# A change to a kernel

A Trainium2 kernel in raw Bass. Each change is traced through the code before it is run; then its result is given, and at the end why.

## The inputs

From the reference program:

~~~python
D_MODEL = 1024
BATCH = 1
SEQ = 256
DEPTH = 2
D_SSD = D_MODEL
SSD_HEADDIM = 64
SSD_HEADS = D_SSD // SSD_HEADDIM
SSD_GROUPS = 4
HEADS_PER_GROUP = SSD_HEADS // SSD_GROUPS
SSD_STATE = 128
CHUNK = 128
CONV_WIDTH = 3
CONV_XBC = D_SSD + 2 * SSD_GROUPS * SSD_STATE
D_SC = D_MODEL
SC_GROUPS = 16
D_MIX = D_SSD + D_SC
D_FF = ((8 * D_MODEL // 3 + 255) // 256) * 256
RMS_EPS = 1e-5
DT_MIN = 1e-3
DT_MAX = 1e-1
IN_COLS = D_SSD + CONV_XBC + 2 * SSD_HEADS + 3 * D_SC
SPLIT_POINTS = (D_SSD,
                D_SSD + CONV_XBC,
                D_SSD + CONV_XBC + SSD_HEADS,
                D_SSD + CONV_XBC + 2 * SSD_HEADS,
                D_SSD + CONV_XBC + 2 * SSD_HEADS + D_SC,
                D_SSD + CONV_XBC + 2 * SSD_HEADS + 2 * D_SC)
_first_inputs = first_inputs
_narrow_inputs = first_inputs
HEAD_DIM = 64
POOL_WIDTH = D_MODEL // 4
POOL_WINDOWS = (2, 4, 8, 16)
N_POOL_GROUPS = len(POOL_WINDOWS)
CONV_WIDTH_2 = (3 * D_MODEL) // 8
TOP_K = 2
def setup_inputs(seed=0):
    out = dict(first_inputs(seed))
    for name, value in second_inputs(seed + 1).items():
        if name != "x":
            out[name + "_2"] = value
    return out
def setup_inputs(seed=0):
    import zlib
    import numpy as np
    out = dict(_drawn_inputs(seed))
    spreads = {}
    factors = {'ada_b_2': 8.0,
     'mix_norm_g_2': 8.0,
     'ffn_norm_g_2': 8.0,
     'pool_w_2': 4.392,
     'pool_scale_2': 8.0,
     'conv_w_2': 6.397,
     'conv_b_2': 64.0,
     'conv_ln_g_2': 51.566,
     'conv_ln_b_2': 64.0,
     'sgu_ln_g_2': 8.0,
     'sgu_ln_b_2': 8.0,
     'sgu_w_2': 2.691,
     'sgu_b_2': 8.0,
     'ffn_w_gate_2': 2.953,
     'ffn_w_up_2': 2.68,
     'ffn_w_down_2': 2.701,
     'router_w_2': 4.314,
     'router_b_2': 59.905,
     'moe_w_gate_2': 4.295,
     'moe_w_up_2': 3.96,
     'moe_w_down_2': 3.96}
    for name, (base, spread) in spreads.items():
        noise = np.random.default_rng([zlib.crc32(name.encode()), seed]).standard_normal(out[name].shape)
        drawn = base * np.exp(spread * noise) if base else spread * noise
        out[name] = __import__('jax').numpy.asarray(drawn.astype(out[name].dtype))
    for name, factor in factors.items():
        out[name] = (out[name] * factor).astype(out[name].dtype)
    return out
~~~

## The kernel

This version passes the check below. Parts that the changes do not touch are left out, as marked.

~~~python
from contextlib import ExitStack
import numpy as np
import concourse.bass as bass
from concourse import mybir
F32, F32R = mybir.dt.float32, mybir.dt.float32r
ACT, ALU = mybir.ActivationFunctionType, mybir.AluOpType
AX = mybir.AxisListType
P = 128
T = 256
D = 1024
KB = D // P
DEPTH = 2
HALF = T // 2
HEADS = 16
XBC = 16
NFF = 2816 // P
NEXP = 8
NFE = 3584 // P
GW = 512
GROUPS = NFE * P // GW
GU = 12 * GROUPS
CAP = P
MORE = 3
TAPS = 31
PE_TAPS = 14
CB = 3
UW = KB * P
SLOTS = 6
PAIRS = SLOTS // 2
LEAD = 4
DEEP = 2 * SLOTS
DPAIRS = DEEP // 2
ADA = DEPTH * 48
WINDOWS = 3
WIN = ADA // WINDOWS
ASLOTS = 4
DENSE = DEPTH * (48 + 16 + 3 * NFF) + DEPTH * (14 + 8) + 3 * NFF
UNITS = DENSE + NEXP * GU
EPS1, EPS2 = 1e-5, 1e-6
COLS = {}
def _columns():
    at = 0
    def add(name, width):
        nonlocal at
        COLS[name] = (at, width)
        at += width
    add("ones", P)
    add("eps", 2)
    for l in range(DEPTH):
        for name, width in (("norm1", 8), ("norm2", 8), ("xw", 3 * XBC), ("xb", XBC), ("sw", 3 * 8),
                            ("gn", 8), ("skip", 8), ("fw", 3 * 2 * NFF), ("fb", 2 * NFF),
                            ("dtb", 32), ("alog", 32), ("wdt", KB * 32)):
            add(f"{name}{l}", width)
        for name, width in (("mixg", 8), ("ffng", 8), ("pscale", 2), ("cw", CB * TAPS), ("cb", CB),
                            ("clg", CB), ("clb", CB), ("slg", CB), ("slb", CB),
                            ("pw", 2 * P), ("sguw", 6 * P), ("sgub", CB * P)):
            add(f"{name}{l}", width)
    for name, width in (("adab", ADA), ("final1", 8), ("final2", 8), ("rw", 64), ("rb", 8), ("ident", P),
                        ("triu", P), ("tril", P), ("rcount", 2 * T), ("before", 64),
                        ("iota", P), ("offset", 16)):
        add(name, width)
    return at
NCOLS = _columns()
EARLY = COLS["sw0"][0]
def build(nc, w_hbm, ada_hbm, cond_hbm, x_hbm, par_hbm, out_hbm):
    with ExitStack() as ctx:
        def sb(name, shape, dt=F32):
            return ctx.enter_context(nc.sbuf_tensor(name, shape, dt))
        def sem(name):
            return ctx.enter_context(nc.semaphore(name))
        par = sb("par", [P, NCOLS])
        raw = sb("raw", [P, SLOTS, UW])
        whi = sb("whi", [P, SLOTS, UW], F32R)
        wlo = sb("wlo", [P, SLOTS, UW], F32R)
        h = sb("h", [P, KB, T])
        nhi = sb("nhi", [P, KB, T], F32R)
        nlo = sb("nlo", [P, KB, T], F32R)
        mhi = sb("mhi", [P, 2 * KB, T], F32R)
        mlo = sb("mlo", [P, 2 * KB, T], F32R)
        area = sb("area", [P, 24, T])
        work = sb("work", [P, 15, T])
        ring = sb("ring", [P, 7, T])
        mod = sb("mod", [P, ADA])
        modg = sb("modg", [P, 4, KB])
        cond = sb("cond", [P, D])
        sml = sb("sml", [P, 12, 64])
        tokF = sb("tokF", [P, 2, 32])
        itab = sb("itab", [P, 16], mybir.dt.int32)
        rows = sb("rows", [P, 2, T])
        row1, rstd = rows[:, 0, :], rows[:, 1, :]
        rowF = rows[0:HEADS, :, :]
        token = sb("token", [P, 1])
        bank = [ctx.enter_context(nc.psum_tensor(f"bank{b}", [P, 2, T], F32)) for b in range(8)]
        def cols(name):
            a, width = COLS[name]
            return par[:, a:a + width]
        def col(name, k=0, width=1):
            a = COLS[name][0] + k
            return par[:, a:a + width]
        def spreader(rows, k):
            a = COLS["ident"][0] + k
            return par[0:rows, a:a + 1].to_broadcast([rows, P])
        def halves(a, n):
            return a.rearrange("p a t -> p (a t)").rearrange("p (k t) -> p k t", k=n)
        xs, Bt, Ct, nf = area[:, 0:8, :], area[:, 8:12, :], area[:, 12:16, :], area[:, 16:24, :]
# ... lines 106 to 120 left out
        short_c, short_p, short_q, short_m = ring[:, 2, :], ring[:, 3, :], ring[:, 4, :], ring[:, 5:7, :]
        PADW = T + 32
        flat = area[:, 0:11, :].rearrange("p a t -> p (a t)")
        glu = flat[:, 0:CB * PADW].rearrange("p (b t) -> p b t", b=CB)
        pl = flat[:, CB * PADW:(CB + 6) * PADW].rearrange("p (b t) -> p b t", b=6)
        cv, pmix = area[:, 11:14, :], area[:, 14:16, :]
        diag = [halves(a[:, 0:PE_TAPS // 2, :], PE_TAPS) for a in (nf, ring, nf)]
        vtok = work[:, 0:3, :].rearrange("p a t -> p (a t)").rearrange("p (c x) -> p c x", c=2)
        gated, sq3, sgate, nmean, vv = (work[:, 3:6, :], work[:, 6:9, :], work[:, 9:11, :],
                                        work[:, 11, :], work[:, 12:15, :])
        s = {}
        for name in """par_in late_in x_in cond_in cond_ready ada_used hi_ready lo_ready unit_done bank_done psum_free
                h_ready sq_ready ssq_ready root_ready n_ready nhi_ready nlo_ready fin_ready
                flin_ready silu_ready hid_ready ahi_ready alo_ready
                xlin_ready xbc_ready dt_ready dtv_ready dta_ready a_ready cum_ready cumv_ready
                score_ready s6_ready bc_ready clamp_ready xtp_ready xtok_ready dec_ready prod_ready y_ready y1_ready
                shortc_ready scq_ready mhi_ready mlo_ready zs_ready ysq_ready gssq_ready groot_ready gy_ready
                gate_ready sum_ready cen_ready csq_ready cssq_ready croot_ready cn_ready
                cs_ready vn_ready vtp_ready vtok_ready smix_ready diff_ready diag_ready taps_ready taps_added pool_ready poolv_ready
                logit_ready rsub_ready rexp_ready sel_ready count_ready tab_ready xt_ready xth_ready
                xtl_ready place_ready xg_ready xgh_ready xgl_ready wpt_ready wptv_ready ht_ready
                yg_ready ys_ready hadd_ready
                out_stored""".split():
            s[name] = sem(name)
        loaded = [sem(f"loaded{k}") for k in range(PAIRS)]
# ... lines 146 to 149 left out
            def __init__(self, u, n, j, i=0):
                self.cu, self.cn, self.cj, self.i = u, n, j, i
                self.u, self.n, self.j = u + 6 * i, n + 4 * i, j + 2 * i
                self.slot, self.bank, self.par = u % SLOTS, bank[4 + n % 4], j % 2
            def ahead(self, k):
                return At(self.cu + k, self.cn, self.cj, self.i)
# ... lines 156 to 165 left out
            def __init__(self, eng, name):
                self.eng, self.sem, self.n, self.i, self.step = eng, sem(name), 0, 0, 0
            def mark(self, ins):
                ins.then_inc(self.sem, 1)
                self.n += 1
            def wait(self):
                self.eng.wait_ge(self.sem, self.n + self.step * self.i)
            def link(self, ins):
                self.mark(ins)
                self.wait()
        XBC_ORDER = [8, 9, 10, 11, 12, 13, 14, 15, 0, 1, 2, 3, 4, 5, 6, 7]
# ... lines 177 to 181 left out
            def unit(kind, at, *args):
                split(at.ahead(LEAD))
                do[kind](at, *args)
            def one(kind, *args):
                nonlocal u, n
                unit(kind, At(u, n, 0), *args)
                u, n = u + 1, n + (kind != "mixdown")
# ... lines 189 to 307 left out
            def part(kind, v, i, *args):
                for k in range(4):
                    unit(kind, At(v + k, 0, 0, i), k, *args)
            def split_more(v, i):
                for k in range(LEAD, SLOTS):
                    split(At(v + k, 0, 0, i))
            def group(q, g, first):
                i, t = 14 * q + 2 * (g - 1), GROUPS * q + g
                part("e_gate", u + 8, i, t)
                if first:
                    do["banks_free"](q)
                do["e_turn"](t - 1)
                part("e_up", u + 12, i, t)
                part("e_down", u + 16, i, t - 1, first)
# ... lines 322 to 351 left out
        OPENS = (1, 3, 6)
        WINDOW_OF = {2: 0, 4: 1, 7: 2}
        DECAYS = ((0, 2, 0, 0, 0), (2, 4, 1, 1, 0), (4, 5, 0, 1, 0), (5, 6, 1, 0, HALF))
        SPLIT_BEFORE = [0, 1, 2, 3, 4, 4, 5, 6, 7, 7]
        def gain(m, k):
            if m < 5:
                return col(("norm10", "norm20", "norm11", "norm21", "final1")[m], k)
            return col("final2", k) if m == 9 else modg[:, m - 5, k:k + 1]
        def shift(m, k):
            a = 48 * ((m - 5) // 2) + 24 * ((m - 5) % 2) + k
            return mod[:, a:a + 1]
        def epsilon(eps):
            return col("eps", (EPS1, EPS2).index(eps))
        def conv_bank(b):
            return bank[(0, 3, 0)[b]][:, b // 2, :]
        def nothing(*args):
            pass
        @block.sync
        def _(sp):
            def load(k, src):
                sp.dma_start(raw[:, 2 * k:2 * k + 2, :].rearrange("p a t -> p (a t)"), src).then_inc(loaded[k], 16)
            def load_deep(k, src):
                sp.dma_start(deep[:, 2 * k:2 * k + 2, :].rearrange("p a t -> p (a t)"), src).then_inc(deep_in[k], 16)
            load(0, w_hbm[0])
            sp.dma_start(h[:, :, :].rearrange("p k t -> p (k t)"), x_hbm).then_inc(s["x_in"], 16)
            sp.dma_start(par[:, 0:EARLY], par_hbm[:, 0:EARLY]).then_inc(s["par_in"], 16)
            for k in range(1, PAIRS):
                load(k, w_hbm[k])
            sp.dma_start(par[:, EARLY:], par_hbm[:, EARLY:]).then_inc(s["late_in"], 16)
            pairs = DENSE // 2 + PAIRS
            turns = (pairs - PAIRS) // PAIRS
            with sp.Fori(0, turns) as i:
                for k in range(PAIRS):
                    src = w_hbm[PAIRS * i + (PAIRS + k)]
                    used = sp.snap(SLOTS * i + (2 * k + 2))
                    sp.wait_ge(s["lo_ready"], used)
                    load(k, src)
            for p in range(PAIRS * (turns + 1), pairs):
                sp.wait_ge(s["lo_ready"], 2 * (p - PAIRS) + 2)
                load(p % PAIRS, w_hbm[p])
            sp.wait_ge(s["tab_ready"], 1)
            passes = sp.value_load(itab[0:1, 15:16], min_val=NEXP, max_val=NEXP + MORE)
            with sp.Fori(0, passes) as q:
                own = sp.value_load(itab[0:1, bass.ds(q, 1)], min_val=0, max_val=NEXP - 1)
                following = sp.value_load(itab[0:1, bass.ds(q + 1, 1)], min_val=0, max_val=NEXP - 1)
                for k in range(PAIRS, DPAIRS):
                    src = w_hbm[own * (GU // 2) + (DENSE // 2 + k)]
                    used = sp.snap(GU * q + (DENSE - DEEP + 2 * k + 2))
                    sp.wait_ge(s["lo_ready"], used)
                    load_deep(k - PAIRS, src)
                with sp.Fori(1, GU // DEEP) as i:
                    for k in range(DPAIRS):
                        src = w_hbm[own * (GU // 2) + (DPAIRS * i + (DENSE // 2 + k))]
                        used = sp.snap(GU * q + (DEEP * i + (DENSE - DEEP + 2 * k + 2)))
                        sp.wait_ge(s["lo_ready"], used)
                        if k < PAIRS:
                            load((DENSE // 2 + k) % PAIRS, src)
                        else:
                            load_deep(k - PAIRS, src)
                for k in range(PAIRS):
                    src = w_hbm[following * (GU // 2) + (DENSE // 2 + k)]
                    used = sp.snap(GU * q + (GU + DENSE - DEEP + 2 * k + 2))
                    sp.wait_ge(s["lo_ready"], used)
                    load((DENSE // 2 + k) % PAIRS, src)
            sp.wait_ge(s["fin_ready"], KB)
            sp.dma_start(out_hbm, nf.rearrange("p k t -> p (k t)")).then_inc(s["out_stored"], 16)
            sp.wait_ge(s["out_stored"], 16)
        @block.tensor
        def _(pe):
            mm = nc.tensor.matmul
            fresh = [0]
            def three(out, slot, tile, xh, xl, start, stop):
                w = slice(tile * P, tile * P + P)
                mm(out, whi[:, slot, w], xh, start=start, stop=False, skip_group_check=True)
                mm(out, wlo[:, slot, w], xh, start=False, stop=False, skip_group_check=True)
                return mm(out, whi[:, slot, w], xl, start=False, stop=stop, skip_group_check=True)
            def up(at, *args):
                pe.wait_ge(s["lo_ready"], at.u + 1)
                if at.cn >= 4:
                    pe.wait_ge(s["psum_free"], at.n - 3)
                for k in range(KB):
                    if fresh[0]:
                        pe.wait_ge(s["nlo_ready"], KB * (fresh[0] - 1) + k + 1)
                    last = three(at.bank[:, 0, :], at.slot, k, nhi[:, k, :], nlo[:, k, :],
                                 k == 0, k == KB - 1)
                fresh[0] = 0
                last.then_inc(s["unit_done"], 1)
            def down_tiles(at, xh, xl, first, final):
                for o in range(KB):
                    last = three(bank[o // 2][:, o % 2, :], at.slot, o, xh, xl, first and o % 2 == 0, final)
                    if final and o in (1, 3, 5):
                        last.then_inc(s["bank_done"], 1)
                last.then_inc(s["unit_done"], 1)
            def mixdown(at, order, b, first, final):
                pe.wait_ge(s["lo_ready"], at.u + 1)
                pe.wait_ge(s["mlo_ready"], order + (4 if first and order >= MIX2 else 1))
                down_tiles(at, mhi[:, b, :], mlo[:, b, :], first, final)
            def down(at, first, final):
                pe.wait_ge(s["lo_ready"], at.u + 1)
                pe.wait_ge(s["alo_ready"], at.j + 1)
                down_tiles(at, ahi[:, at.par, :], alo[:, at.par, :], first, final)
            def norm(m, eps, how):
                for k in range(KB):
                    if k % 2 == 0:
                        pe.wait_ge(s["sq_ready"], 4 * m + k // 2 + 1)
                    last = mm(bank[0][:, 0, :], cols("ones"), nf[:, k, :], start=k == 0, stop=k == KB - 1)
                last.then_inc(s["ssq_ready"], 1)
                if how in ("first", "split", "shift"):
                    fresh[0] = SPLIT_BEFORE[m] + 1
            def dt(l):
                if l == 0:
                    pe.wait_ge(s["late_in"], 16)
                for c in range(2):
                    for k in range(KB):
                        last = mm(bank[0][:, 0, 32 * c:32 * c + 32], nf[:, k, HALF * c:HALF * c + HALF],
                                  col(f"wdt{l}", 32 * k, 32), start=k == 0, stop=k == KB - 1)
                last.then_inc(s["dt_ready"], 1)
            def cum(l):
                pe.wait_ge(s["a_ready"], l + 1)
                a = sml[:, 0, :].rearrange("p (c h) -> p c h", c=2)
# ... lines 472 to 484 left out
                mm(b[:, 0:HALF], a[:, 0, 16:32], tril, start=False, stop=True)
                mm(b[:, HALF:T], a[:, 1, 16:32], tril, start=True, stop=True).then_inc(s["cum_ready"], 1)
            def ssd_scores(l, j):
                g, it = j // 2, 8 * l + j
# ... lines 489 to 539 left out
            def squares(at, count, src):
                pe.wait_ge(s["csq_ready"], count)
                for b in range(CB):
                    last = mm(at.bank[:, 1, :], cols("ones"), sq3[:, b, :], start=b == 0, stop=b == CB - 1)
                last.then_inc(s["cssq_ready"], 1)
# ... lines 545 to 572 left out
            def su(at, l, b):
                up(at)
                if b < 2:
                    pe.wait_ge(s["taps_added"], CB * l + b + 2)
                    pe.wait_ge(s["diff_ready"], 2 * l + b + 1)
                    mm(bank[(3, 0)[b]][:, 0, :], col(f"pw{l}", P * b, P), pl[:, 4 + b, 16:16 + T],
                       start=True, stop=True).then_inc(s["pool_ready"], 1)
            def wide(b):
                return bank[b][:, :, :].rearrange("p a t -> p (a t)")
            def route(n):
# ... lines 583 to 601 left out
                mm(o[:, 16:24], ones, sel[:, 0:8], start=True, stop=False)
                mm(o[:, 16:24], ones, sel[:, 8:16], start=False, stop=True).then_inc(s["count_ready"], 1)
                pe.wait_ge(s["xtl_ready"], 4)
                pe.wait_ge(s["tab_ready"], 1)
            def moved(out, xh, xl, slot, w, start, stop):
                mm(out, xh, whi[:, slot, w], start=start, stop=False, skip_group_check=True)
                mm(out, xh, wlo[:, slot, w], start=False, stop=False, skip_group_check=True)
                return mm(out, xl, whi[:, slot, w], start=False, stop=stop, skip_group_check=True)
# ... lines 610 to 617 left out
            def turn_place(q):
                pe.wait_ge(s["place_ready"], 2 * q + 2)
                for c in range(2):
                    last = nc.tensor.transpose(bank[0][:, 0, HALF * c:HALF * c + HALF], wplace[:, c, :], cols("ident"))
                last.then_inc(s["wpt_ready"], 1)
                pe.wait_ge(s["xgh_ready"], q + 1)
                pe.wait_ge(s["xgl_ready"], q + 1)
            def e_hidden(at, k, b):
                pe.wait_ge(s["lo_ready"], at.u + 1)
                for kk in range(2):
                    x = 2 * k + kk
                    last = moved(wide(b), xgh[:, x, :], xgl[:, x, :], at.slot, slice(GW * kk, GW * kk + GW),
                                 x == 0, x == KB - 1)
                last.then_inc(s["unit_done"], 1)
            def e_gate(at, k, t):
                if k == 0:
                    pe.wait_ge(s["silu_ready"], 3 * NFF + t)
                e_hidden(at, k, 4)
            def e_up(at, k, t):
                if k == 0:
                    pe.wait_ge(s["hid_ready"], 2 * NFF + t)
                e_hidden(at, k, 5)
            def banks_free(q):
                pe.wait_ge(s["hadd_ready"], q + 1)
                pe.wait_ge(s["wptv_ready"], q + 1)
            def e_turn(t):
                pe.wait_ge(s["hid_ready"], t + (2 * NFF + 1))
                for b in range(4):
                    last = nc.tensor.transpose(wide(6)[:, P * b:P * b + P], eh[:, b, :], cols("ident"))
                last.then_inc(s["ht_ready"], 1)
            def e_down(at, k, t, first):
                pe.wait_ge(s["lo_ready"], at.u + 1)
                if k == 0:
                    pe.wait_ge(s["alo_ready"], t + (3 * NFF + 1))
                for b in range(2):
                    last = moved(wide(b), hth[:, k, :], htl[:, k, :], at.slot, slice(GW * b, GW * b + GW),
                                 first and k == 0, k == 3)
                last.then_inc(s["unit_done"], 1)
            def scatter(q, u):
                pe.wait_ge(s["yg_ready"], 2 * q + 2)
                for o in range(KB):
                    last = mm(bank[(2, 3, 6, 7)[o // 2]][:, o % 2, :], yg[:, o // 4, P * (o % 4):P * (o % 4) + P],
                              wplace_t, start=True, stop=True)
                last.then_inc(s["ys_ready"], 1)
# ... lines 662 to 673 left out
        def _(act):
            A, copy = nc.scalar.activation, nc.scalar.copy
            act.wait_ge(s["par_in"], 16)
            def split(at):
                src, landed, count = at.source()
                act.wait_ge(landed, count)
                if at.cu >= SLOTS:
                    act.wait_ge(s["unit_done"], at.u - (SLOTS - 1))
                copy(whi[:, at.slot, :], src).then_inc(s["hi_ready"], 1)
            def norm(m, eps, how):
                for q in range(4):
                    if m == 0:
                        act.wait_ge(s["x_in"], 16)
                    else:
                        act.wait_ge(s["h_ready"], 4 * (m - 1) + q + 1)
                    A(nf[:, 2 * q:2 * q + 2, :], h[:, 2 * q:2 * q + 2, :], ACT.Square).then_inc(s["sq_ready"], 1)
                act.wait_ge(s["ssq_ready"], m + 1)
                A(row1, bank[0][:, 0, :], ACT.Sqrt, scale=1.0 / D, bias=epsilon(eps)).then_inc(s["root_ready"], 1)
                if how in ("first", "split", "shift"):
                    for k in range(KB):
                        act.wait_ge(s["n_ready"], KB * SPLIT_BEFORE[m] + k + 1)
                        if how == "shift":
                            ins = A(nhi[:, k, :], nf[:, k, :], ACT.Identity, bias=shift(m, k))
                        else:
                            ins = copy(nhi[:, k, :], nf[:, k, :])
                        ins.then_inc(s["nhi_ready"], 1)
            def xbc(at, l, k, b):
                act.wait_ge(s["unit_done"], at.u + 1)
                if k >= 2:
                    act.wait_ge(s["xbc_ready"], 16 * l + k - 1)
                A(ring[:, k % 2, :], at.bank[:, 0, :], ACT.Identity, bias=col(f"xb{l}", b),
                  scale=col(f"xw{l}", 3 * b + 1)).then_inc(s["xlin_ready"], 1)
                if k:
                    xbc_silu(at.n, k - 1)
            def xbc_silu(done, k):
                act.wait_ge(s["psum_free"], done)
                A(area[:, XBC_ORDER[k], :], ring[:, k % 2, :], ACT.Silu).then_inc(s["xbc_ready"], 1)
            def xbc_last(n, l):
                xbc_silu(n, XBC - 1)
                if l == 0:
                    act.wait_ge(s["cond_in"], 16)
                    A(cond[:, :], cond[:, :], ACT.Silu).then_inc(s["cond_ready"], 1)
            def dt(l):
                if l == 0:
                    act.wait_ge(s["late_in"], 16)
                act.wait_ge(s["dtv_ready"], 2 * l + 1)
                A(sml[:, 3, :], sml[:, 2, :], ACT.Exp).then_inc(s["dta_ready"], 1)
                A(sml[:, 7, 0:32], cols(f"alog{l}"), ACT.Exp).then_inc(s["dta_ready"], 1)
                act.wait_ge(s["dtv_ready"], 2 * l + 2)
                A(sml[:, 5, :], sml[:, 4, :], ACT.Ln).then_inc(s["dta_ready"], 1)
            def ssd_scores(l, j):
# ... lines 725 to 740 left out
                for r in range(2):
                    act.wait_ge(s["clamp_ready"], 2 * it + r + 1)
                    A(dec[:, r, :, :], dec[:, r, :, :], ACT.Exp, scale=-1.0).then_inc(s["dec_ready"], 1)
            def sc_c(at, l, j):
                act.wait_ge(s["psum_free"], at.n)
                act.wait_ge(s["unit_done"], at.u + 1)
                copy(short_c, at.bank[:, 0, :]).then_inc(s["shortc_ready"], 1)
            def sc_v(at, l, j):
                act.wait_ge(s["psum_free"], at.n + 1)
                A(short_q, short_p, ACT.Copy, scale=col(f"sw{l}", 3 * j + 1)).then_inc(s["scq_ready"], 1)
            def sc_b(at, l, j):
                act.wait_ge(s["psum_free"], at.n + 1)
                copy(mhi[:, 8 + j, :], short_m[:, j % 2, :]).then_inc(s["mhi_ready"], 1)
            def z(at, l, j):
                act.wait_ge(s["unit_done"], at.u + 1)
                A(ring[:, j % 2, :], at.bank[:, 0, :], ACT.Silu).then_inc(s["zs_ready"], 1)
                act.wait_ge(s["psum_free"], at.n + 1)
                A(xs[:, j, :], y1[:, j, :], ACT.Square).then_inc(s["ysq_ready"], 1)
            def group_norm(at, l):
                for q in range(2):
                    act.wait_ge(s["psum_free"], at.n + q + 1)
                    A(work[:, 2 * q:2 * q + 2, :], work[:, 2 * q:2 * q + 2, :],
                      ACT.Sqrt).then_inc(s["groot_ready"], 1)
                for k in range(KB):
                    act.wait_ge(s["gy_ready"], 8 * l + k + 1)
                    copy(mhi[:, k, :], y1[:, k, :]).then_inc(s["mhi_ready"], 1)
            def f_lin(at, l, dst, b):
                act.wait_ge(s["unit_done"], at.u + 1)
                A(dst[:, at.par, :], at.bank[:, 0, :], ACT.Identity,
                  bias=par[:, bass.ds(b + COLS[f"fb{l}"][0], 1)],
                  scale=par[:, bass.ds(3 * b + (COLS[f"fw{l}"][0] + 1), 1)]).then_inc(s["flin_ready"], 1)
            def f_gate(at, l):
                f_lin(at, l, fg, at.j - NFF * l)
            def f_up(at, l):
                f_lin(at, l, fu, at.j + (NFF - NFF * l))
                act.wait_ge(s["psum_free"], at.n)
                A(fs[:, at.par, :], fg[:, at.par, :], ACT.Silu).then_inc(s["silu_ready"], 1)
            def f_hid(at, l):
                act.wait_ge(s["hid_ready"], at.j + 1)
                copy(ahi[:, at.par, :], fa[:, at.par, :]).then_inc(s["ahi_ready"], 1)
            def d_gate(at, l):
                act.wait_ge(s["unit_done"], at.u + 1)
                A(fs[:, at.par, :], at.bank[:, 0, :], ACT.Silu).then_inc(s["silu_ready"], 1)
            def d_hid(at, l):
                act.wait_ge(s["psum_free"], at.n)
                copy(ahi[:, at.par, :], fa[:, at.par, :]).then_inc(s["ahi_ready"], 1)
            def squares(at, count, src):
                for b in range(CB):
                    act.wait_ge(s["cen_ready"], CB * (count - 1) + b + 1)
                    last = A(sq3[:, b, :], src[:, b, :], ACT.Square)
                last.then_inc(s["csq_ready"], 1)
                act.wait_ge(s["cssq_ready"], count)
                A(row1, at.bank[:, 1, :], ACT.Sqrt, scale=1.0 / (CB * P), bias=epsilon(EPS2)).then_inc(s["croot_ready"], 1)
            def sv(at, l, b):
                if b == 0:
                    act.wait_ge(s["nlo_ready"], KB * (SPLIT_BEFORE[2 * DEPTH + 1 + 2 * l] + 1))
                if b < 2:
                    diagonals(l, b)
            def conv(glu_done, l, b):
                if b == 1:
                    act.wait_ge(s["taps_ready"], CB * l + 1)
                    diagonals(l, 2)
            def diagonals(l, b):
                for k in range(PE_TAPS):
                    last = A(diag[b][:, k, :], cols("ident"), ACT.Copy, scale=col(f"cw{l}", TAPS * b + TAPS - PE_TAPS + k))
                last.then_inc(s["diag_ready"], 1)
            def sgu_turn(l):
                for c in range(2):
                    act.wait_ge(s["vtp_ready"], 2 * l + c + 1)
                    copy(vtok[:, c, :], bank[1 + c][:, :, :].rearrange("p a t -> p (a t)")[:, 0:CB * P]
                         ).then_inc(s["vtok_ready"], 1)
            def cgate(at, l, b):
                act.wait_ge(s["unit_done"], at.u + 1)
                if b == 2:
                    act.wait_ge(s["psum_free"], at.n - 2)
                A(sgate[:, b % 2, :], at.bank[:, 0, :], ACT.Sigmoid).then_inc(s["gate_ready"], 1)
            def su(at, l, b):
                act.wait_ge(s["psum_free"], at.n + 1)
                copy(mhi[:, 5 + b, :], gated[:, b, :]).then_inc(s["mhi_ready"], 1)
                if b < 2:
                    act.wait_ge(s["poolv_ready"], 2 * l + b + 1)
                    copy(mhi[:, b, :], pmix[:, b, :]).then_inc(s["mhi_ready"], 1)
            def conv_norm(l):
                for b in range(CB):
                    act.wait_ge(s["cn_ready"], CB * l + b + 1)
                    A(cv[:, b, :], cv[:, b, :], ACT.Silu, bias=col(f"clb{l}", b)).then_inc(s["cs_ready"], 1)
                for b in range(CB):
                    act.wait_ge(s["cs_ready"], CB * l + b + 1)
                    copy(mhi[:, 2 + b, :], cv[:, b, :]).then_inc(s["mhi_ready"], 1)
            def wide(b):
                return bank[b][:, :, :].rearrange("p a t -> p (a t)")
            def route(n):
                for b in range(4):
                    act.wait_ge(s["xt_ready"], b + 1)
                    copy(xth[:, b // 2, GW * (b % 2):GW * (b % 2) + GW], wide(b)).then_inc(s["xth_ready"], 1)
                act.wait_ge(s["rsub_ready"], 2)
                A(sml[:, 3, 0:16], sml[:, 2, 0:16], ACT.Exp).then_inc(s["rexp_ready"], 1)
                act.wait_ge(s["tab_ready"], 1)
            def gather(q):
                act.wait_ge(s["xg_ready"], 2 * q + 1)
                for b in range(2):
                    last = copy(xgh[:, 4 * b:4 * b + 4, :].rearrange("p k t -> p (k t)"), wide(2 + b))
                last.then_inc(s["xgh_ready"], 1)
            def turn_place(q):
                act.wait_ge(s["wpt_ready"], q + 1)
                copy(wplace_t, bank[0][:, 0, :]).then_inc(s["wptv_ready"], 1)
            def e_gate(at, k, t):
                if k == 3:
                    act.wait_ge(s["unit_done"], at.u + 1)
                    act.wait_ge(s["hid_ready"], t + 2 * NFF)
                    A(es, wide(4), ACT.Silu).then_inc(s["silu_ready"], 1)
            def e_turn(t):
                act.wait_ge(s["ht_ready"], t + 1)
                copy(hth.rearrange("p k t -> p (k t)"), wide(6)).then_inc(s["ahi_ready"], 1)
            def scatter(q, u):
                act.wait_ge(s["unit_done"], GU * q + (u + GU))
                for b in range(2):
                    copy(yg[:, b, :], wide(b)).then_inc(s["yg_ready"], 1)
# ... lines 859 to 870 left out
        def _(pool):
            def load(g, u):
                pool.dma_start(adaring[g], ada_hbm[u]).then_inc(ada_in[g], 16)
            pool.wait_ge(s["late_in"], 16)
            pool.dma_start(cond[:, :], cond_hbm).then_inc(s["cond_in"], 16)
            for w in range(WINDOWS):
                pool.wait_ge(s["nlo_ready"], KB * (SPLIT_BEFORE[OPENS[w]] + 1))
                for g in range(ASLOTS):
                    load(g, WIN * w + g)
                with pool.Fori(0, WIN // ASLOTS - 1) as k:
                    for g in range(ASLOTS):
                        pool.wait_ge(s["ada_used"], ASLOTS * k + (WIN * w + g + 1))
                        load(g, ASLOTS * k + (WIN * w + ASLOTS + g))
        @block.vector
        def _(dve):
            TT, TS, STT, copy = (nc.vector.tensor_tensor, nc.vector.tensor_scalar,
                                 nc.vector.scalar_tensor_tensor, nc.vector.tensor_copy)
            MUL, ADD, SUB = ALU.mult, ALU.add, ALU.subtract
            ch = Chain(dve, "vchain")
            def split(at):
                dve.wait_ge(s["hi_ready"], at.u + 1)
                TT(wlo[:, at.slot, :], at.source()[0], whi[:, at.slot, :].bitcast(F32),
                   SUB).then_inc(s["lo_ready"], 1)
            def rest(dst, src, hi, ready, count, done):
                dve.wait_ge(s[ready], count)
                TT(dst, src, hi.bitcast(F32), SUB).then_inc(s[done], 1)
            def mix_rest(order, b, src):
                rest(mlo[:, b, :], src, mhi[:, b, :], "mhi_ready", order + 1, "mlo_ready")
            def taps(dst, src, w):
                ch.link(STT(dst[:, 1:T], src[:, 0:T - 1], w(0), dst[:, 1:T], MUL, ADD))
                return STT(dst[:, 0:T - 1], src[:, 1:T], w(2), dst[:, 0:T - 1], MUL, ADD)
            def modulation(w):
                a = WIN * w
                dve.wait_ge(s["ada_used"], WIN * (w + 1))
                ch.link(TT(mod[:, a:a + WIN], mod[:, a:a + WIN], col("adab", a, WIN), ADD))
                for g in range(a // KB, (a + WIN) // KB):
                    if g % 3 == 1:
                        name = ("mixg", "ffng")[g // 3 % 2]
                        ins = STT(modg[:, g // 3, :], mod[:, KB * g:KB * g + KB], 1.0, cols(f"{name}{g // 6}"), ADD, MUL)
                ch.link(ins)
            def norm(m, eps, how):
                if m in WINDOW_OF:
                    modulation(WINDOW_OF[m])
                dve.wait_ge(s["root_ready"], m + 1)
                ch.link(nc.vector.reciprocal(rstd[:, :], row1[:, :]))
                for k in range(KB):
                    dst = h if how == "plain" else nf
                    ins = STT(dst[:, k, :], h[:, k, :], gain(m, k), rstd[:, :], MUL, MUL)
                    if how == "plain":
                        if k % 2:
                            ins.then_inc(s["h_ready"], 1)
                    elif how == "last":
                        ins.then_inc(s["fin_ready"], 1)
                    else:
                        if how == "whole":
                            ch.link(ins)
                            ins = TS(nf[:, k, :], nf[:, k, :], shift(m, k), None, ADD)
                        ins.then_inc(s["n_ready"], 1)
                        if k and how != "whole":
                            norm_rest(m, k - 1)
                if how in ("first", "split", "shift"):
                    norm_rest(m, KB - 1)
            def norm_rest(m, k):
                if 5 <= m < 8:
                    dve.wait_ge(s["nhi_ready"], KB * SPLIT_BEFORE[m] + k + 1)
                    STT(nlo[:, k, :], nf[:, k, :], shift(m, k), nhi[:, k, :].bitcast(F32),
                        ADD, SUB).then_inc(s["nlo_ready"], 1)
                    return
                rest(nlo[:, k, :], nf[:, k, :], nhi[:, k, :], "nhi_ready", KB * SPLIT_BEFORE[m] + k + 1, "nlo_ready")
            def xbc(at, l, k, b):
                dve.wait_ge(s["xlin_ready"], 16 * l + k + 1)
                taps(ring[:, k % 2, :], at.bank[:, 0, :],
                     lambda t: col(f"xw{l}", 3 * b + t)).then_inc(s["psum_free"], 1)
            def dt(l):
                if l == 0:
                    dve.wait_ge(s["late_in"], 16)
                a, x, nx, e, u, lnu, ea, t, r, d = (sml[:, k, :] for k in (0, 1, 2, 3, 4, 5, 7, 8, 9, 10))
                dve.wait_ge(s["dt_ready"], l + 1)
                for c in range(2):
                    w = slice(32 * c, 32 * c + 32)
                    ins = TT(x[:, w], bank[0][:, 0, w], cols(f"dtb{l}"), ADD)
                ch.link(ins)
                STT(nx, x, -1.0, x, MUL, ALU.min).then_inc(s["dtv_ready"], 1)
                dve.wait_ge(s["dta_ready"], 3 * l + 1)
                TS(u, e, 1.0, None, ADD).then_inc(s["dtv_ready"], 1)
                dve.wait_ge(s["dtv_ready"], 2 * l + 2)
                ch.link(TS(t, u, -1.0, 1.0, MUL, ADD))
                TT(t, t, e, ADD)
                ch.link(nc.vector.reciprocal(r, u))
                ch.link(TT(t, t, r, MUL))
                dve.wait_ge(s["dta_ready"], 3 * l + 3)
                ch.link(STT(d, x, 0.0, lnu, ALU.max, ADD))
                ch.link(TT(d, d, t, ADD))
                for c in range(2):
                    w = slice(32 * c, 32 * c + 32)
                    ins = STT(a[:, w], d[:, w], -1.0, ea[:, 0:32], MUL, MUL)
                ins.then_inc(s["a_ready"], 1)
            def cum(l):
                dve.wait_ge(s["cum_ready"], l + 1)
                copy(tokF[:, :, :].rearrange("p c h -> p (c h)"), bank[1][:, 0, 0:64]).then_inc(s["cumv_ready"], 1)
                copy(rowF[:, 0, :], bank[2][0:16, 0, :]).then_inc(s["cumv_ready"], 1)
                copy(rowF[:, 1, :], bank[3][0:16, 0, :]).then_inc(s["cumv_ready"], 1)
# ... lines 973 to 993 left out
            def ssd_out(l, j):
                it = 8 * l + j
                dve.wait_ge(s["y_ready"], it + 1)
                STT(y1[:, j, :], xs[:, j, :], col(f"skip{l}", j), bank[3][:, 0, :], MUL, ADD).then_inc(s["y1_ready"], 1)
                mix_rest(16 * l + j, 8 + j, short_m[:, j % 2, :])
            def sc_v(at, l, j):
                dve.wait_ge(s["unit_done"], at.u + 1)
                dve.wait_ge(s["shortc_ready"], 8 * l + j + 1)
                TT(short_p, short_c, at.bank[:, 0, :], MUL).then_inc(s["psum_free"], 2)
            def sc_b(at, l, j):
                dve.wait_ge(s["scq_ready"], 8 * l + j + 1)
                ch.link(taps(short_q, short_p, lambda t: col(f"sw{l}", 3 * j + t)))
                dve.wait_ge(s["unit_done"], at.u + 1)
                TT(short_m[:, j % 2, :], short_q, at.bank[:, 0, :], MUL).then_inc(s["psum_free"], 1)
            def z(at, l, j):
                dve.wait_ge(s["zs_ready"], 8 * l + j + 1)
                if j == 0:
                    dve.wait_ge(s["y1_ready"], 8 * l + 8)
                TT(y1[:, j, :], y1[:, j, :], ring[:, j % 2, :], MUL).then_inc(s["psum_free"], 1)
# ... lines 1013 to 1028 left out
            def residual(u, gate):
                for k in range(KB):
                    if k % 2 == 0 and k < KB - 2:
                        dve.wait_ge(s["bank_done"], 3 * residuals[0] + k // 2 + 1)
                    elif k == KB - 2:
                        dve.wait_ge(s["unit_done"], u)
                    if gate is None and k % 2:
                        TT(h[:, k - 1:k + 1, :], bank[k // 2][:, :, :], h[:, k - 1:k + 1, :],
# ... lines 1037 to 1043 left out
            def f_taps(at, l, dst, b):
                taps(dst[:, at.par, :], at.bank[:, 0, :],
                     lambda t: par[:, bass.ds(3 * b + (COLS[f"fw{l}"][0] + t), 1)]).then_inc(s["psum_free"], 1)
            def f_gate(at, l):
                dve.wait_ge(s["flin_ready"], 2 * at.j + 1)
                f_taps(at, l, fg, at.j - NFF * l)
            def f_up(at, l):
                dve.wait_ge(s["flin_ready"], 2 * at.j + 2)
                f_taps(at, l, fu, at.j + (NFF - NFF * l))
                dve.wait_ge(s["silu_ready"], at.j + 1)
                dve.wait_ge(s["psum_free"], at.n + 1)
                TT(fa[:, at.par, :], fs[:, at.par, :], fu[:, at.par, :], MUL).then_inc(s["hid_ready"], 1)
            def modulate(w, i, g):
                if g == 0:
                    dve.wait_ge(s["cond_ready"], 1)
                dve.wait_ge(ada_in[g], 16 * i + (16 * (WIN // ASLOTS) * w + 16))
                STT(adaring[g], adaring[g], 1.0, cond[:, :], MUL, MUL,
                    accum_out=mod[:, bass.ds(ASLOTS * i + (WIN * w + g), 1)]).then_inc(s["ada_used"], 1)
            def hid(at, l):
                rest(alo[:, at.par, :], fa[:, at.par, :], ahi[:, at.par, :], "ahi_ready", at.j + 1, "alo_ready")
            def d_up(at, l):
                dve.wait_ge(s["silu_ready"], at.j + 1)
                dve.wait_ge(s["unit_done"], at.u + 1)
                TT(fa[:, at.par, :], fs[:, at.par, :], at.bank[:, 0, :], MUL).then_inc(s["psum_free"], 2)
            def sv(at, l, b):
                if b == 0:
                    ch.link(nc.vector.memset(flat[:, 0:(CB + 1) * PADW], 0.0))
                dve.wait_ge(s["unit_done"], at.u + 1)
                copy(vv[:, b, :], at.bank[:, 0, :]).then_inc(s["psum_free"], 1)
# ... lines 1073 to 1080 left out
            def sgu_norm(l):
                for b in range(CB):
                    last = STT(vv[:, b, :], vv[:, b, :], col(f"slg{l}", b), rstd[:, :], MUL, MUL)
                ch.link(last)
                for b in range(CB):
                    last = TS(vv[:, b, :], vv[:, b, :], col(f"slb{l}", b), None, ADD)
                last.then_inc(s["vn_ready"], 1)
            def cval(at, l, b):
                dve.wait_ge(s["gate_ready"], CB * l + b + 1)
                dve.wait_ge(s["unit_done"], at.u + 1)
                TT(glu[:, b, 15:15 + T], sgate[:, b % 2, :], at.bank[:, 0, :], MUL).then_inc(s["psum_free"], 2)
# ... lines 1092 to 1100 left out
            def conv_add(l, b):
                ch.wait()
                dve.wait_ge(s["taps_ready"], CB * l + b + 1)
                TT(cv[:, b, :], conv_bank(b), cv[:, b, :], ADD).then_inc(s["taps_added"], 1)
            def conv_last(l):
                conv_add(l, CB - 1)
                dve.wait_ge(s["taps_added"], CB * (l + 1))
# ... lines 1108 to 1141 left out
            def conv_norm(l):
                for b in range(CB):
                    STT(cv[:, b, :], cv[:, b, :], col(f"clg{l}", b), rstd[:, :], MUL, MUL).then_inc(s["cn_ready"], 1)
                for b in range(CB):
                    mix_rest(MIX2 + 8 * l + 5 + b, 2 + b, cv[:, b, :])
            def wide(b):
                return bank[b][:, :, :].rearrange("p a t -> p (a t)")
# ... lines 1149 to 1154 left out
                def across(a):
                    return a.rearrange("p (e j) -> p e j", e=1).to_broadcast([P, NEXP, NEXP])
# ... lines 1157 to 1216 left out
            def gather(q):
                dve.wait_ge(s["xg_ready"], 2 * q + 2)
                for b in range(2):
                    last = copy(xgl[:, 4 * b:4 * b + 4, :].rearrange("p k t -> p (k t)"), wide(4 + b))
                last.then_inc(s["xgl_ready"], 1)
            def e_up(at, k, t):
                if k == 3:
                    dve.wait_ge(s["silu_ready"], 3 * NFF + 1 + t)
                    dve.wait_ge(s["unit_done"], at.u + 1)
                    TT(eh.rearrange("p k t -> p (k t)"), es, wide(5), MUL).then_inc(s["hid_ready"], 1)
            def e_turn(t):
                dve.wait_ge(s["ahi_ready"], 3 * NFF + 1 + t)
                TT(htl.rearrange("p k t -> p (k t)"), wide(6), hth.rearrange("p k t -> p (k t)").bitcast(F32),
                   SUB).then_inc(s["alo_ready"], 1)
            def scatter_add(q):
                dve.wait_ge(s["ys_ready"], q + 1)
                gate = 48 * (DEPTH - 1) + 40
                for k in range(KB):
                    last = STT(h[:, k, :], bank[(2, 3, 6, 7)[k // 2]][:, k % 2, :], mod[:, gate + k:gate + k + 1],
                               h[:, k, :], MUL, ADD)
                last.then_inc(s["hadd_ready"], 1)
            def experts_done(passes):
                dve.wait_ge(s["hadd_ready"], passes + 1)
                nc.vector.memset(token[:, :], 0.0).then_inc(s["h_ready"], 4)
# ... lines 1241 to 1252 left out
def _up(w):
    k, n = w.shape
    return w.reshape(k // P, P, n // P, P).transpose(2, 1, 0, 3).reshape(n // P, P, UW)
def _down(w):
    return w.reshape(-1, P, UW)
def _hidden(units, gate, up, down):
    g, u, d = _up(gate), _up(up), _down(down)
    for j in range(len(g)):
        units += [g[j], u[j]] + ([d[j - 1]] if j else [])
    units.append(d[-1])
# ... lines 1263 to 1296 left out
    par = np.zeros((P, NCOLS), np.float32)
    def put(name, a, rows=P):
        at, width = COLS[name]
        par[0:rows, at:at + width] = a
    def feat(v):
        v = np.asarray(v)
        v = v.reshape(-1, v.shape[-1] // P, P)
        return v.transpose(2, 1, 0).reshape(P, -1)
    def all_rows(v):
        return np.broadcast_to(np.asarray(v).reshape(1, -1), (P, np.size(v)))
# ... lines 1307 to 1356 left out
def kernel(**inputs):
# ... lines 1358 to 1369 left out
    args = [nc.dram_tensor(name, a.shape, F32, kind="ExternalInput").ap() for name, a in arrays.items()]
    out = nc.dram_tensor("out_t", (P, KB * T), F32, kind="ExternalOutput").ap()
# ... lines 1372 to 1376 left out
~~~

## The check

Each version is built for the chip and then run in the instruction-level simulator with its race detector on. The run must end, and the outputs must be finite and agree with the reference within bounds. A version can fail by a data race, a semaphore race, a deadlock, NaN or inf, wrong values, a read of memory that it has not written, or a refusal by the build. The simulator fills memory that was never written with NaN and refuses most reads of bytes that still belong to an earlier tile.

## Change 1, to the kernel above

~~~diff
--- before.py
+++ after.py
@@ -87,6 +87,8 @@
         tokF = sb("tokF", [P, 2, 32])
         itab = sb("itab", [P, 16], mybir.dt.int32)
         rows = sb("rows", [P, 2, T])
+        root = sb("root", [P, 2])
+        inverse = sb("inverse", [P, 2])
         row1, rstd = rows[:, 0, :], rows[:, 1, :]
         rowF = rows[0:HEADS, :, :]
         token = sb("token", [P, 1])
@@ -130,7 +132,7 @@
                                         work[:, 11, :], work[:, 12:15, :])
         s = {}
         for name in """par_in late_in x_in cond_in cond_ready ada_used hi_ready lo_ready unit_done bank_done psum_free
-                h_ready sq_ready ssq_ready root_ready n_ready nhi_ready nlo_ready fin_ready
+                h_ready sq_ready ssq_ready root_ready inverse_ready scale_ready n_ready nhi_ready nlo_ready fin_ready
                 flin_ready silu_ready hid_ready ahi_ready alo_ready
                 xlin_ready xbc_ready dt_ready dtv_ready dta_ready a_ready cum_ready cumv_ready
                 score_ready s6_ready bc_ready clamp_ready xtp_ready xtok_ready dec_ready prod_ready y_ready y1_ready
@@ -419,22 +421,46 @@
         @block.tensor
         def _(pe):
             mm = nc.tensor.matmul
-            fresh = [0]
+            fresh, paired = [0], [False]
             def three(out, slot, tile, xh, xl, start, stop):
                 w = slice(tile * P, tile * P + P)
                 mm(out, whi[:, slot, w], xh, start=start, stop=False, skip_group_check=True)
                 mm(out, wlo[:, slot, w], xh, start=False, stop=False, skip_group_check=True)
                 return mm(out, whi[:, slot, w], xl, start=False, stop=stop, skip_group_check=True)
+            def up_two(at, other):
+                pe.wait_ge(s["lo_ready"], other.u + 1)
+                if other.cn >= 4:
+                    pe.wait_ge(s["psum_free"], other.n - 3)
+                for k in range(KB):
+                    w = slice(k * P, k * P + P)
+                    pe.wait_ge(s["nhi_ready"], KB * (fresh[0] - 1) + k + 1)
+                    for a in (at, other):
+                        mm(a.bank[:, 0, :], whi[:, a.slot, w], nhi[:, k, :], start=k == 0, stop=False,
+                           skip_group_check=True)
+                        mm(a.bank[:, 0, :], wlo[:, a.slot, w], nhi[:, k, :], start=False, stop=False,
+                           skip_group_check=True)
+                for a in (at, other):
+                    for k in range(KB):
+                        w = slice(k * P, k * P + P)
+                        if a is at:
+                            pe.wait_ge(s["nlo_ready"], KB * (fresh[0] - 1) + k + 1)
+                        last = mm(a.bank[:, 0, :], whi[:, a.slot, w], nlo[:, k, :], start=False, stop=k == KB - 1,
+                                  skip_group_check=True)
+                    last.then_inc(s["unit_done"], 1)
             def up(at, *args):
+                if fresh[0]:
+                    up_two(at, At(at.cu + 1, at.cn + 1, at.cj))
+                    fresh[0], paired[0] = 0, True
+                    return
+                if paired[0]:
+                    paired[0] = False
+                    return
                 pe.wait_ge(s["lo_ready"], at.u + 1)
                 if at.cn >= 4:
                     pe.wait_ge(s["psum_free"], at.n - 3)
                 for k in range(KB):
-                    if fresh[0]:
-                        pe.wait_ge(s["nlo_ready"], KB * (fresh[0] - 1) + k + 1)
                     last = three(at.bank[:, 0, :], at.slot, k, nhi[:, k, :], nlo[:, k, :],
                                  k == 0, k == KB - 1)
-                fresh[0] = 0
                 last.then_inc(s["unit_done"], 1)
             def down_tiles(at, xh, xl, first, final):
                 for o in range(KB):
@@ -454,8 +480,15 @@
                 for k in range(KB):
                     if k % 2 == 0:
                         pe.wait_ge(s["sq_ready"], 4 * m + k // 2 + 1)
-                    last = mm(bank[0][:, 0, :], cols("ones"), nf[:, k, :], start=k == 0, stop=k == KB - 1)
+                    for c in range(2):
+                        last = mm(bank[0][:, 0, c:c + 1], nf[:, k, HALF * c:HALF * c + HALF], col("ones"),
+                                  start=k == 0 and c == 0, stop=k == KB - 1, skip_group_check=True)
                 last.then_inc(s["ssq_ready"], 1)
+                pe.wait_ge(s["inverse_ready"], m + 1)
+                for c in range(2):
+                    last = mm(bank[0][:, 1, HALF * c:HALF * c + HALF], inverse[:, c:c + 1].to_broadcast([P, P]),
+                              cols("ident"), start=True, stop=True)
+                last.then_inc(s["scale_ready"], 1)
                 if how in ("first", "split", "shift"):
                     fresh[0] = SPLIT_BEFORE[m] + 1
             def dt(l):
@@ -688,7 +721,7 @@
                         act.wait_ge(s["h_ready"], 4 * (m - 1) + q + 1)
                     A(nf[:, 2 * q:2 * q + 2, :], h[:, 2 * q:2 * q + 2, :], ACT.Square).then_inc(s["sq_ready"], 1)
                 act.wait_ge(s["ssq_ready"], m + 1)
-                A(row1, bank[0][:, 0, :], ACT.Sqrt, scale=1.0 / D, bias=epsilon(eps)).then_inc(s["root_ready"], 1)
+                A(root[:, :], bank[0][:, 0, 0:2], ACT.Sqrt, scale=1.0 / D, bias=epsilon(eps)).then_inc(s["root_ready"], 1)
                 if how in ("first", "split", "shift"):
                     for k in range(KB):
                         act.wait_ge(s["n_ready"], KB * SPLIT_BEFORE[m] + k + 1)
@@ -912,10 +945,11 @@
                 if m in WINDOW_OF:
                     modulation(WINDOW_OF[m])
                 dve.wait_ge(s["root_ready"], m + 1)
-                ch.link(nc.vector.reciprocal(rstd[:, :], row1[:, :]))
+                nc.vector.reciprocal(inverse[:, :], root[:, :]).then_inc(s["inverse_ready"], 1)
+                dve.wait_ge(s["scale_ready"], m + 1)
                 for k in range(KB):
                     dst = h if how == "plain" else nf
-                    ins = STT(dst[:, k, :], h[:, k, :], gain(m, k), rstd[:, :], MUL, MUL)
+                    ins = STT(dst[:, k, :], h[:, k, :], gain(m, k), bank[0][:, 1, :], MUL, MUL)
                     if how == "plain":
                         if k % 2:
                             ins.then_inc(s["h_ready"], 1)
@@ -926,10 +960,9 @@
                             ch.link(ins)
                             ins = TS(nf[:, k, :], nf[:, k, :], shift(m, k), None, ADD)
                         ins.then_inc(s["n_ready"], 1)
-                        if k and how != "whole":
-                            norm_rest(m, k - 1)
                 if how in ("first", "split", "shift"):
-                    norm_rest(m, KB - 1)
+                    for k in range(KB):
+                        norm_rest(m, k)
             def norm_rest(m, k):
                 if 5 <= m < 8:
                     dve.wait_ge(s["nhi_ready"], KB * SPLIT_BEFORE[m] + k + 1)
~~~

### Trace

1. The diff, hunk by hunk.
- SBUF `root` and `inverse`, [P,2] fp32 each, are added.
- Semaphores `inverse_ready` and `scale_ready` are added.
- PE `up` gets `up_two` for the first two units after a norm. It touches banks 4..7, `nhi`, `nlo`, `lo_ready`, `psum_free` and `unit_done`.
- PE `norm` sums squares into `bank[0][:, 0, 0:2]`, then writes `bank[0][:, 1, :]` from `inverse` and `cols("ident")`.
- ACT `norm` takes the root of two columns into `root`.
- DVE `norm` takes the reciprocal into `inverse`, and its eight STTs read `bank[0][:, 1, :]` instead of SBUF `rstd`.
- The `norm_rest` calls move after all eight STTs.

2. Space. The two new tensors take 8 bytes per partition each, so the growth is negligible.

3. Shapes of the sum. The stationary operand is `nf[:, k, 128c:128c+128]` and the moving operand is `col("ones")`, [P,1]. The output is 128 tokens by 1. Could column 1 lack a start? `start=k == 0 and c == 0` clears the written bits of the whole bank; at k=0, c=1 the bit is clear, so the matmul overwrites, and k=1..7 add. The Trainium skill (PSUM page) describes this idiom for disjoint columns. Closed.

4. Root and inverse. PE increments `ssq_ready` to m+1, ACT writes `root`, DVE waits `root_ready` m+1 and writes `inverse`, and PE waits `inverse_ready` m+1. The stationary operand [k,m'] is inverse[k,c] and the moving operand is the identity, so out[m',n] = inverse[n,c], one reciprocal root per token on every partition. That is the right value. Reuse at m+1: ACT rewrites `root` only after `ssq_ready` m+2, which PE issues after its wait on `inverse_ready` m+1, so the reciprocal has finished. DVE rewrites `inverse` only after that root, hence after the scale matmuls, since matmuls complete in program order. Closed.

5. Who writes `cols("ident")` before its first read, at m=0? `par` arrives in two DMAs: `par_hbm[:, 0:EARLY]` with `par_in`, and `par_hbm[:, EARLY:]` with `late_in`. `EARLY = COLS["sw0"][0]`. `_columns` adds ones, eps, norm10, norm20, xw0, xb0, then sw0; `ident` is added in the last loop, after `adab`, `final1`, `final2`, `rw`, `rb`. So `ident` lies in the late part. "ones", "eps" and the gain "norm10" are early, which is why the old norm 0 needed only `par_in`.

6. Which waits precede the m=0 scale matmul on PE? In PE `norm` they are `sq_ready` 1..4 and `inverse_ready` 1. `sq_ready` comes from ACT, which has waited `par_in` and `x_in`. `inverse_ready` comes from DVE after `root_ready` 1, and that from ACT after `ssq_ready` 1. None of these printed links carries `late_in`. The printed waits on it stand in `dt(l)` on PE, ACT and DVE under `if l == 0`, and on the pool queue. `dt` multiplies `nf` of the normalised values, so it comes after norm 0. The driver lines at the head and tail of the blocks are partly left out, but a wait on `late_in` at PE's start would make the one in `dt` idle. So nothing printed orders the late DMA's write before this read.

7. Does DMA issue order help? SP issues weights 0, h, early par, weights 1 and 2, then the late par. The late one is issued last, behind two loads of 128 × 2 × 1024 × 4 bytes = 1 MiB each. The Trainium skill (DMA page) states that only the completion semaphore orders a reader and that queues do not complete in FIFO order. Norm 0 can start once weights 0, h and early par have landed. The read of `ident` is therefore unordered with a write in flight, and if it runs first it reads bytes never written. This is a finding: a data race between a DMA write and a PE read of SBUF.

8. Who still reads bank 0 when PE writes it next? For split norms, the next PE work is `up_two`, which writes banks 4..7 and waits `nlo_ready` up to KB; `norm_rest` now follows all STTs, so later users of bank 0 such as `dt` are covered. Norm 4 differs. `SPLIT_BEFORE` is 4 at both m=4 and m=5, so norm 4 is not split. Norm 5 waits `h_ready` 4·4+q+1 = 17..20; four residuals give 16, so 17..20 come from norm 4's "plain" branch, one per odd k.

9. Trip at m=5. DVE finishes k=1, `h_ready` is 17, ACT squares columns 0 and 1 of h, and `sq_ready` becomes 21. PE then issues its k=0 matmul into `bank[0][:, 0, 0:1]`. DVE's k=2..7 STTs of norm 4 may still be reading `bank[0][:, 1, :]`. The bytes differ, but the bank and all four quadrants are the same. The Trainium skill (PSUM page) calls a PE write against a VectorE read of one bank × quadrant a collision whatever the columns. The old code read `rstd` in SBUF, so `root_ready` sufficed. The driver's call order is left out, but the h counts leave no reason for an intervening wait. This is a second finding of the same kind, later in the run.

10. `up_two`. The first unit u uses slots u and u+1 and banks of n and n+1. `lo_ready` reaches other.u+1 = u+2, which covers both. Splits run four ahead, so slot u+1 does not need unit u done. Both groups start at k=0 in separate banks, and `unit_done` is raised for `at` and then `other`. The second `up` call is skipped by `paired`. `At(...)` drops i; whether a first unit stands in a loop lies in `walk`, whose lines are partly left out.

11. `norm_rest` moved. ACT's nhi copy k waits `n_ready`, DVE's rest waits `nhi_ready`, and PE waits `nhi_ready` then `nlo_ready`. The chain is one-way and has no cycle. DVE reading one PSUM tensor per STT with `h` in SBUF is legal. Closed.

12. Weighing. The read of `ident` in norm 0 comes first and is unordered on every schedule; the bank 0 conflict between norms 4 and 5 follows. Early execution of the matmul could instead surface as NaN or an unwritten read, but the missing order against the DMA in flight is the fault itself. The forecast is a data race.

Verdict before the run: it fails with a data race (chance of passing: 4 in 100).

### Result

The version read memory that it had not written, or went out of bounds.

~~~text
RuntimeError: Attempt to read data for sbuf tensor par (id: 6) accessed memory that's uninitialized
~~~

## Trying a fix

Steps 5 to 7 found it: tensor `par` is read at `ident` before the late DMA lands, so the message says uninitialized. PE must wait for `late_in` before norm 0's scale matmuls. Step 9's bank 0 overlap, and likely norm 8's, need waits for DVE's reads too.

~~~diff
--- before.py
+++ after.py
@@ -485,4 +485,6 @@
                                   start=k == 0 and c == 0, stop=k == KB - 1, skip_group_check=True)
                 last.then_inc(s["ssq_ready"], 1)
+                if m == 0:
+                    pe.wait_ge(s["late_in"], 16)
                 pe.wait_ge(s["inverse_ready"], m + 1)
                 for c in range(2):
@@ -490,4 +492,8 @@
                               cols("ident"), start=True, stop=True)
                 last.then_inc(s["scale_ready"], 1)
+                if how == "plain":
+                    pe.wait_ge(s["h_ready"], 4 * (m + 1))
+                elif how == "whole":
+                    pe.wait_ge(s["n_ready"], KB * (SPLIT_BEFORE[m] + 1))
                 if how in ("first", "split", "shift"):
                     fresh[0] = SPLIT_BEFORE[m] + 1
~~~

SP issues the late load before any of its waits, so the new wait on `late_in` ends. At norm 4 `h_ready` reaches 20, and at norm 8 `n_ready` reaches 64, both without further PE work, so neither wait should deadlock. Split norms keep PE off bank 0 through `nlo_ready`. The remaining risk is `up_two`: its second unit rests on left-out driver lines, which likely pair the first two units outside a loop. Chance of passing: 80 in 100.

The patched version passed the check.

The pass bears out the `late_in` cause; the patched version was not run on a chip. The patch cures the fault, giving up norm 0's overlap with the late load from the scale matmuls on. "ident" could instead be placed below `EARLY` in `_columns`. The `"plain"` wait also holds back norm 5's sums. No run tested either bank 0 wait alone, and the `"whole"` one guesses at left-out lines of `route`.

## Why change 1 failed

Before the change, the norm took its parameters at m = 0 from the early load alone, and `rstd` reached every partition without a read of `ident`.

A chip would be exposed too: a matmul that ran first would take stale bytes into the scale of norm 0, and could give wrong values without an error.

The trace in hindsight. Steps 5 to 7 found the cause. Step 12 went wrong in naming the outcome. It held that "the missing order against the DMA in flight is the fault itself" and chose the data race. Yet the check's own text lists "a read of memory that it has not written" apart, and step 7 had already written that such a matmul "reads bytes never written". SP issues `par_hbm[:, EARLY:]` after weights 1 and 2, two 1 MiB loads, while norm 0 up to its scale matmuls needs only weights 0, h and the early part; that order made the unwritten read the likelier first stop.

Step 9's second finding was not reached by the failing run, so no run shows it failing. The patched version has PE wait for `h_ready` 20 after norm 4, which orders norm 5's first matmuls after all of norm 4's STTs. The counts in steps 8 and 9, `h_ready` 17 to 20 and `sq_ready` 21, agree with the code.

To carry over. When a change reads a constant earlier than before, find which partial load brings its columns and whether that load's semaphore reaches the reader; if the read can run before the load lands and nothing else has written those bytes, the simulator may stop at an unwritten read rather than report a race.
